# A change to a kernel

A Trainium2 kernel in raw Bass. Each change is traced through the code before it is run; then its result is given, and at the end why.

## The inputs

From the reference program:

~~~python
D_MODEL = 1024
BATCH = 1
SEQ = 256
DEPTH = 2
GRID_W = 64
CTX_LEN = 256
N_MIXERS = 4
ALPHA = (2 * DEPTH) ** 0.25
BETA = (8 * DEPTH) ** -0.25
LN_EPS = 1e-5
SHORT_CONV = 3
MOD_CHUNKS = 6
HY_ORDER = 2
HY_BANDS = 8
HY_EMB = 1 + 2 * HY_BANDS
HY_FILTER_W = 64
HY_TARGET = 1e-2
HY_FAST = 0.3
HY_SLOW = 1.5
RW_HEAD = 64
RW_HEADS = D_MODEL // RW_HEAD
RW_DECAY_LORA = 64
RW_AAA_LORA = 64
RW_GATE_LORA = 160
RW_GN_EPS = 64e-5
SSD_INNER = 2 * D_MODEL
SSD_HEAD = 64
SSD_HEADS = SSD_INNER // SSD_HEAD
SSD_STATE = 128
SSD_GROUPS = 4
SSD_CHUNK = 64
GDN_HEAD = 128
GDN_QK_HEADS = D_MODEL // GDN_HEAD
GDN_V_HEADS = 2 * GDN_QK_HEADS
GDN_CHUNK = 64
FFN_DENSE = 2816
N_EXPERTS = 8
TOP_K = 2
FFN_EXPERT = 3584
F32 = jnp.float32
kernel_name = 'hybrid_hyena_rwkv7_ssd_gdn_moe_trunk'
~~~

The reference program's inputs, by name, type and shape:

~~~text
x: float32 [1, 256, 1024]
c: float32 [1, 1024]
ctx: float32 [1, 256, 1024]
c_ctx: float32 [1024]
mod_w: float32 [2, 1024, 6144]
mod_b: float32 [2, 6144]
ln_g: float32 [2, 2, 1024]
ln_b: float32 [2, 2, 1024]
hy_w_in: float32 [1024, 3072]
hy_b_in: float32 [3072]
hy_conv_w: float32 [3, 3072]
hy_conv_b: float32 [3072]
hy_f_w1: float32 [17, 64]
hy_f_b1: float32 [64]
hy_f_w2: float32 [64, 64]
hy_f_b2: float32 [64]
hy_f_freq: float32 [2, 64]
hy_f_w3: float32 [64, 4096]
hy_decay: float32 [4, 1024]
hy_skip: float32 [2, 1024]
hy_w_out: float32 [1024, 1024]
hy_b_out: float32 [1024]
rw_mu: float32 [6, 1024]
rw_w_rkv: float32 [3, 1024, 1024]
rw_w0: float32 [2, 1024]
rw_w1: float32 [2, 1024, 64]
rw_w2: float32 [2, 64, 1024]
rw_a0: float32 [2, 1024]
rw_a1: float32 [2, 1024, 64]
rw_a2: float32 [2, 64, 1024]
rw_g1: float32 [1024, 160]
rw_g2: float32 [160, 1024]
rw_k_k: float32 [1024]
rw_k_a: float32 [1024]
rw_r_k: float32 [16, 64]
rw_lnx_g: float32 [1024]
rw_lnx_b: float32 [1024]
rw_w_out: float32 [1024, 1024]
ssd_w_in: float32 [1024, 5184]
ssd_conv_w: float32 [3, 3072]
ssd_conv_b: float32 [3072]
ssd_dt_bias: float32 [2, 32]
ssd_A_log: float32 [2, 32]
ssd_d_skip: float32 [32]
ssd_norm_g: float32 [2048]
ssd_w_out: float32 [2048, 1024]
gdn_w_in: float32 [1024, 6208]
gdn_conv_w: float32 [3, 4096]
gdn_dt_bias: float32 [2, 16]
gdn_A_log: float32 [2, 16]
gdn_norm_g: float32 [128]
gdn_w_out: float32 [2048, 1024]
ffn_w13: float32 [1, 1024, 5632]
ffn_w2: float32 [1, 2816, 1024]
moe_router: float32 [1, 1024, 8]
moe_w13: float32 [1, 8, 1024, 7168]
moe_w2: float32 [1, 8, 3584, 1024]
~~~

## The kernel

This version passes the check below. Parts that the changes do not touch are left out, as marked.

~~~python
from contextlib import ExitStack
import math
import numpy as np
import concourse.bass as bass
from concourse import mybir
F32 = mybir.dt.float32
I32 = mybir.dt.int32
U32 = mybir.dt.uint32
ALU = mybir.AluOpType
ACT = mybir.ActivationFunctionType
AXX = mybir.AxisListType.X
P = 128
D = 1024
KT = D // P
SEQ = 256
T = 2 * SEQ
NB = T // P
# ... lines 18 to 25 left out
C = 64
HN = 64
RW_GN_EPS = 64e-5
DECAY = math.exp(-0.5)
GATE_LORA = 160
# ... lines 31 to 37 stand in the diff
ROWS = {}
def _rows():
    at = 0
    for tile, names in enumerate([
# ... lines 42 to 54 left out
def constants():
    f64 = np.float64
    i = np.arange(P)
    ident = np.eye(P)
    mean = np.full((P, P), 1.0 / D)
    same_head = (i[:, None] // HN == i[None, :] // HN).astype(f64)
    common = np.concatenate([ident, mean, same_head, same_head / HN, np.ones((P, P)),
                             np.tile(np.arange(N_EXP), (P, 1)), i[:, None] < i[None, :], np.tile(i, (P, 1))], 1)
    L = SEQ
    t = np.arange(L, dtype=f64)
    w = 2 * np.pi * (np.arange(L) + 0.5) / (2 * L)
    ang = t[:, None] * w[None, :]
    fwd = np.concatenate([np.cos(ang), -np.sin(ang)], 1)
    fwd = fwd.reshape(2, P, 2 * L).transpose(1, 0, 2).reshape(P, -1)
    inv = np.concatenate([np.cos(ang).T, -np.sin(ang).T], 0) / L
    inv = inv.reshape(4, P, L).transpose(1, 0, 2).reshape(P, -1)
    t01 = np.arange(L, dtype=np.float32) / np.float32(max(L - 1, 1))
    bands = np.linspace(1e-4, HY_BANDS - 1, HY_BANDS, dtype=np.float32)
    a32 = (np.float32(2.0 * math.pi / L) * np.arange(L, dtype=np.float32)[:, None] * bands[None, :]).astype(f64)
    feats = np.zeros((P, L))
    feats[:HY_EMB] = np.concatenate([t01[:, None], np.cos(a32), -np.sin(a32)], 1).T
    negt = np.zeros((P, L))
    negt[0] = -t01
    notfirst = (i > 0).astype(f64)[:, None]
    layer0 = np.concatenate([fwd, inv, feats, negt, notfirst], 1)
    row, col = i[:, None], i[None, :]
    block = row // C == col // C
# ... lines 82 to 105 stand in the diff
def _expert_steps():
    pe, act, dve = [], [], []
    for j in range(EJ):
        pe += [f"gate{j}"] + [f"turned{j - 1}"] * (j > 0) + ["shares_turned"] * (j == 4) + [f"up{j}"]
# ... lines 110 to 112 left out
    last = EJ - 1
# ... lines 114 to 120 left out
        self.eng, self.sem, self.n, self.base, self.off = eng, sem, 0, 0, 0
# ... lines 122 to 173 left out
def build(nc, a, out, consts, upto=99, dump=None):
    ctx = ExitStack()
    with ctx, nc.allow_non_contiguous_dma(reason="a few short columns"):
        sems = {}
        def sem(name):
            name = IN_GROUP.get(name, (name,))[0]
            if name not in sems:
                sems[name] = ctx.enter_context(nc.semaphore(name))
            return sems[name]
        arena = ctx.enter_context(nc.sbuf_tensor("arena", [P, 53000], F32))
        bank = [ctx.enter_context(nc.psum_tensor(f"bank{i}", [P, 512], F32)) for i in range(8)]
        at = [0]
        def mark(n=None):
            if n is not None:
                at[0] = n
            return at[0]
        def sb(*shape):
            n = int(np.prod(shape))
            v = arena[:, at[0]:at[0] + n]
            at[0] += n
            assert at[0] <= 53000, at[0]
            if len(shape) == 2:
                v = v.rearrange("p (a b) -> p a b", b=shape[1])
            if len(shape) == 3:
                v = v.rearrange("p (a b c) -> p a b c", b=shape[1], c=shape[2])
            return v
        common = sb(7 * P + N_EXP)
        expert_no = common[:, 5 * P:5 * P + N_EXP]
        before, slot_no = common[:, 5 * P + N_EXP:6 * P + N_EXP], common[:, 6 * P + N_EXP:]
        ident, meanm, heads1, heads64, ones = (common[:, P * j:P * (j + 1)] for j in range(5))
# ... lines 204 to 209 left out
        table = mark()
# ... lines 211 to 239 left out
        mod_rows0 = arena[:, work:work + 6 * D]
        mark(work)
        Hf = sb(FT * T)
        H = Hf.rearrange("p (f t) -> p f t", t=T)
        SQ = sb(KT, T)
        sil = [sb(T), sb(T)]
        rt = [sb(T), sb(T)]
        std, rstd = sb(T), sb(T)
        mod_rows1 = sb(6 * D)
        mark(table)
# ... lines 250 to 257 stand in the diff
        pair_end = mark()
        XK, XV, XR = sb(KT, T), sb(KT, T), sb(KT, SEQ)
        HW, HA, G1a, G1b = sb(T), sb(T), sb(SEQ), sb(SEQ)
        YT = sb(KT, SEQ)
        mark(ring_at)
        lw1, la1, lg1 = sb(KT, P), sb(KT, P), sb(KT, GATE_LORA)
        mark(table + 3400)
# ... lines 265 to 267 left out
        mark(ring_at)
        Kf, KK, KS, Vf, Vt, Rf, Gf = sb(T), sb(T), sb(T), sb(T), sb(NB, P), sb(SEQ), sb(SEQ)
        At, Bt, Kt = ([sb(T), sb(T)] for _ in range(3))
        Rt = [sb(SEQ), sb(SEQ)]
        DC, KD = [sb(8), sb(8)], sb(SEQ)
# ... lines 273 to 286 stand in the diff
        YF, YS, YN = sb(SEQ), sb(SEQ), sb(SEQ)
        assert mark() <= pair_end, (mark(), pair_end)
        mark(table)
# ... lines 290 to 295 left out
        passes = sb(1).bitcast(I32)
# ... lines 297 to 299 left out
        assert mark() <= table + 3400
        mark(xt_at)
# ... lines 302 to 314 left out
        assert mark() <= 53000
        def col(name, j):
# ... lines 317 to 324 left out
        seg = [slice(0, SEQ), slice(SEQ, T)]
        def dcol(name, i):
            tile, first, n = ROWS[name]
            return vec[:, bass.ds(tile * P + first + i, 1)]
        def each4(m):
# ... lines 330 to 335 stand in the diff
            return slice(HN * h, HN * h + HN)
        def waiter(eng, i):
            def w(name, c):
                if name in IN_GROUP:
                    _, n, size = IN_GROUP[name]
                    eng.wait_ge(sem(name), i * 2 * size + (c - 1) * size + n + 1)
                else:
                    eng.wait_ge(sem(name), i * PER[name] + c)
            return w
        def settle(eng):
            eng.sem_inc(sem("settled"), 1)
# ... lines 347 to 353 left out
        def _(sp):
            ld = Ring(sp, w_loaded)
            def load(name, dst, src, n=16):
                sp.dma_start(dst, src).then_inc(sem(name), 16)
# ... lines 358 to 393 left out
            if upto >= 3:
# ... lines 395 to 403 left out
                        s = ld.slot_to_load((sem("out_full"), 8 + m + 1))
                        sp.dma_start(ring[s][:, 0:11 * P].rearrange("p (k n) -> p k n", n=P),
                                     w2[:, g, :, m * P:(m + 1) * P]).then_inc(w_loaded[s], 16)
# ... lines 407 to 414 stand in the diff
                    load("ld_lora", la1[:, :, d * HN:(d + 1) * HN], a["rw_a1"][d].rearrange("(k p) n -> p k n", p=P))
                load("ld_lora", lg1, a["rw_g1"].rearrange("(k p) n -> p k n", p=P))
            if upto >= 5:
# ... lines 418 to 429 left out
            if upto >= 6:
                sp.wait_ge(sem("pair_done"), KT + 1)
# ... lines 432 to 462 left out
        def _(pe):
# ... lines 464 to 487 left out
            for n in range(2):
                for q in range(4):
# ... lines 490 to 496 left out
                    for j in range(2):
                        cs = slice((2 * n + j) * D + half * 512, (2 * n + j) * D + half * 512 + 512)
# ... lines 499 to 655 left out
            if upto >= 5:
                pe.sem_inc(sem("stage_free"), 1)
                pe.wait_ge(sem("lora_taken"), 4)
                pe.wait_ge(sem("ld_table1"), 32)
                with pe.Fori(0, KT) as i:
                    w = waiter(pe, i)
                    mm = pe.matmul
# ... lines 663 to 667 left out
                    for d in range(2):
                        r = hd(d)
                        mm(bank[3 + d][:, :], w2s[r, :], HW[r, :], start=True, stop=True).then_inc(sem("proj"), 1)
                        mm(bank[5 + d][:, :], a2s[r, :], HA[r, :], start=True, stop=True).then_inc(sem("proj"), 1)
# ... lines 672 to 678 left out
                    mm(bank[7][:, 0:SEQ], g2b[0:32, :], G1b[0:32, :], start=False, stop=True).then_inc(sem("proj"), 1)
                    w("k_copied", 1)
                    w("ksq", 1)
                    mm(bank[0][:, :], heads1, KS, start=True, stop=True).then_inc(sem("ksum"), 1)
                    w("v_copied", 1)
                    for b in range(NB):
                        last = pe.transpose(bank[1][:, b * P:(b + 1) * P], Vf[:, b * P:(b + 1) * P], ident)
# ... lines 686 to 694 left out
                    for d in range(2):
                        for j, (src, name) in enumerate(((At, "a_t"), (Bt, "b_t"), (Kt, "k_t"))):
                            w(name, d + 1)
                            if d == 1:
                                (w("z1_ready", 2), w("wu_ready", 2), w("mo_ready", 1), w("nd_ready", 1), w("gt_ready", 1))
                            for b in range(NB):
# ... lines 701 to 761 stand in the diff
                        settle(pe)
# ... lines 763 to 769 stand in the diff
                            for c in range(8):
# ... lines 771 to 789 stand in the diff
                    for st in range(1, 8):
                        for d in range(2):
                            c = CHUNKS[d][st]
                            w("st_ready", 2 * (st - 1) + d + 1)
                            settle(pe)
                            if st < 7:
                                for h in range(2):
                                    last = mm(bank[d][hd(h), 0:C], MO[d][hd(h), c, :], ST[d][hd(h), st, :],
                                              start=True, stop=True)
                                last.then_inc(sem("st_full"), 1)
                            if st >= 4:
                                if st == 4 and d == 0:
                                    w("gt_ready", 2)
                                    settle(pe)
                                x = (c - 4) * C
                                for h in range(2):
                                    last = mm(bank[7][hd(h), x:x + C], ST[d][hd(h), st, :], GT[d][hd(h), x:x + C],
# ... lines 807 to 809 left out
                    mm(bank[2][:, 0:SEQ], heads1, KD, start=True, stop=True).then_inc(sem("bonus_full"), 1)
                    w("y_copied", 1)
                    mm(bank[0][:, 0:SEQ], heads64, YF, start=True, stop=True).then_inc(sem("gn_mean"), 1)
                    w("gn_sq", 1)
                    mm(bank[1][:, 0:SEQ], heads64, YS, start=True, stop=True).then_inc(sem("gn_var"), 1)
                pe.wait_ge(sem("pair_done"), KT + 1)
# ... lines 816 to 826 left out
            if upto >= 7:
                pe.wait_ge(sem("ld_router"), 16)
                pe.wait_ge(sem("u_ready"), 3)
                for tt in range(2):
                    cs = slice(SEQ + tt * P, SEQ + tt * P + P)
# ... lines 832 to 934 left out
        def _(act):
# ... lines 936 to 940 left out
            for k in range(KT):
                act.wait_ge(pe_x, k + 1)
                act.copy(XT[:, k, :], bank[1 + k % 4][:, :]).then_inc(sem("x_taken"), 1)
# ... lines 944 to 961 left out
            def modulation(layer):
                dst = [mod_rows0, mod_rows1][layer]
                act.sem_inc(sem("mod_taken"), 6)
                def round_(c0, j):
                    act.wait_ge(sem("mod_full"), c0 + j + 1 + 24 * layer)
                    b = (ring_start[layer] + j) % RN
                    act.copy(dst[0:2, bass.ds((c0 + j) * 256, 256)], bank[b][0:2, 0:256]).then_inc(sem("mod_taken"), 1)
# ... lines 969 to 972 left out
            def layer_norm(n, layer, j, width=T):
# ... lines 974 to 979 left out
                for k in range(KT):
                    act.wait_ge(sem("ln_scaled"), 8 * (n - 1) + k + 1)
                    act.activation(XT[:, k, cols], XT[:, k, cols], ACT.Identity,
                                   bias=col("ln_b", (2 * layer + j) * KT + k)).then_inc(sem("ln_done"), 1)
            if upto >= 2:
                for m in range(24):
# ... lines 986 to 988 left out
                    act.activation(pad[m % 2][:, :, 1:SEQ + 1], bank[m % 4][:, :].rearrange("p (s t) -> p s t", s=2),
                                   ACT.Identity, bias=col("hy_b_in", m)).then_inc(sem("proj_taken"), 1)
# ... lines 991 to 1007 left out
            if upto >= 4:
# ... lines 1009 to 1011 left out
                act.copy(HA, bank[1][:, :]).then_inc(sem("lora_taken"), 1)
# ... lines 1013 to 1015 left out
            if upto >= 5:
                with act.Fori(0, KT) as i:
# ... lines 1018 to 1020 left out
                    act.copy(Kf, bank[0][:, :]).then_inc(sem("k_copied"), 1)
# ... lines 1022 to 1029 left out
                    act.copy(Rf, bank[2][:, 0:SEQ]).then_inc(sem("r_copied"), 1)
                    w("proj", 7)
                    act.copy(Vf, bank[1][:, :]).then_inc(sem("v_copied"), 1)
                    w("proj", 8)
                    act.copy(Gf, bank[7][:, 0:SEQ]).then_inc(sem("g_copied"), 1)
# ... lines 1035 to 1037 left out
                    act.copy(Vt, b4(1)).then_inc(sem("vt_ready"), 1)
                    for d in range(2):
                        w("decayed", d + 1)
                        if d == 1:
                            w("k_t", 1)
                            w("r_t", 1)
# ... lines 1044 to 1047 left out
                    for d in range(2):
                        w("tr_full", 3 * d + 1)
                        for h in range(2):
                            if d == 1:
                                w("wu_full", h + 1)
                            act.copy(Q[h][:, :, 0:C], b4(2)[:, :, hd(h)]).then_inc(sem("q_ready"), 1)
                        w("tr_full", 3 * d + 2)
                        if d == 1:
                            w("n_full", 1)
# ... lines 1057 to 1076 stand in the diff
                    act.activation(YS, YN, ACT.Square).then_inc(sem("gn_sq"), 1)
                    w("gn_var", 1)
                    act.activation(YS, bank[1][:, 0:SEQ], ACT.Sqrt, bias=eps[:, 1:2]).then_inc(sem("gn_std"), 1)
            if upto >= 6:
                layer_norm(3, 1, 0, SEQ)
            if upto >= 7:
                act.wait_ge(sem("tok_full"), 1)
                for tt in range(2):
                    for h in range(2):
                        act.copy(XTOK[:, tt, h * 512:h * 512 + 512], bank[1 + 2 * tt + h][:, :]).then_inc(sem("tok_taken"), 1)
                act.wait_ge(sem("gap"), 1)
                act.activation(w12[:, :, 1:2], w12[:, :, 0:1], ACT.Exp).then_inc(sem("gap_exp"), 1)
                for tt in range(2):
                    for h in range(2):
                        act.wait_ge(sem("tok_full"), 2 if 2 * tt + h < 3 else 3)
                        act.copy(UTOK[:, tt, h * 512:h * 512 + 512], bank[(5, 6, 7, 1)[2 * tt + h]][:, :])\
                            .then_inc(sem("tok_taken"), 1)
                for n in range(6):
                    act.wait_ge(sem("row_full"), 4 * n + 4)
                    row = (rowG, rowg, rowb)[n // 2]
                    act.copy(row[:, (n % 2) * 512:(n % 2) * 512 + 512], bank[2 + n][:, :]).then_inc(sem("row_taken"), 1)
# ... lines 1098 to 1102 left out
                def copy_hidden(j, item):
                    step(act, "expert_products", f"turned{j}", item)
                    act.copy(HT[j % 2].rearrange("p a b -> p (a b)"), bank[6][:, :]).then_inc(sem("expert_copies"), 1)
# ... lines 1106 to 1132 left out
        def _(pool):
            for n in range(2):
                for q in range(4):
# ... lines 1136 to 1140 left out
                    cs = slice(half * 512, half * 512 + 512)
                    pool.tensor_tensor(kcs[:, 0, tt, cs], pr[0], pr[1], ALU.add).then_inc(sem("pool_taps"), 1)
                    pool.tensor_tensor(kcs[:, 1, tt, cs], pr[0], pr[1], ALU.subtract).then_inc(sem("taps_ready"), 1)
            if upto >= 2:
                for g in range(8):
                    for f in range(2):
# ... lines 1147 to 1151 left out
                        pool.tensor_tensor(Y[:, g % 2, 2 + f, :], pr[2], pr[3], ALU.add)\
# ... lines 1153 to 1156 left out
            if upto >= 5:
                pool.wait_ge(sem("ld_table1"), 32)
                with pool.Fori(0, KT) as i:
                    w = waiter(pool, i)
                    w("kk_raw", 1)
                    pool.tensor_tensor(KS, KK, KK, ALU.mult).then_inc(sem("ksq"), 1)
                    for d in range(2):
                        w("decayed", d + 1)
                        pool.tensor_tensor(SG[d], CS, SG[d], ALU.subtract).then_inc(sem("excl"), 1)
# ... lines 1166 to 1185 stand in the diff
            link(dve.memset(eps[:, 0:1], LN_EPS))
            link(dve.memset(eps[:, 1:2], RW_GN_EPS))
            link(dve.memset(eps[:, 2:3], 1e-6))
# ... lines 1189 to 1196 left out
            for j in range(2):
# ... lines 1198 to 1201 left out
                link(dve.tensor_scalar(arg, bank[5 + j][0:HY_W, 0:SEQ], hcol[0:HY_W, j:j + 1],
                                       hcol[0:HY_W, 2 + j:3 + j], ALU.add, ALU.mult))
# ... lines 1204 to 1228 left out
            def modulation(layer):
# ... lines 1230 to 1233 left out
                ps = bank[6][:, 0:96].rearrange("p (j s) -> p j s", s=2)
# ... lines 1235 to 1260 left out
            def residual(n, layer, gate, bias, b0, streams=(0, 1)):
                for m in range(KT):
                    dve.wait_ge(sem("out_full"), 8 * (n - 1) + m + 1)
                    t = rt[m % 2]
                    for s in streams:
                        g = mv(layer, gate, m, s)
                        ps = bank[b0 + m % 4][:, seg[s]]
# ... lines 1268 to 1272 left out
                    dve.scalar_tensor_tensor(out=XT[:, m, c], in0=XT[:, m, c], scalar=float(ALPHA), in1=t[:, c],
                                             op0=ALU.mult, op1=ALU.add).then_inc(sem("residual_done"), 1)
            if upto >= 2:
# ... lines 1276 to 1280 left out
                for m in range(24):
# ... lines 1282 to 1291 left out
                    dve.scalar_tensor_tensor(out=dst, in0=pd[:, :, 2:SEQ + 2], scalar=col("hy_conv_w", 48 + m), in1=dst,
                                             op0=ALU.mult, op1=ALU.add).then_inc(sem("conv_done"), 1)
                dve.wait_ge(sem("conv_done"), 24)
                def products(n, g):
                    half, s = g // 2, g % 2
                    cs = slice(half * 512, half * 512 + 512)
# ... lines 1298 to 1343 left out
            if upto >= 4:
# ... lines 1345 to 1359 left out
                def mix(dst, j):
                    for k in range(KT):
                        last = dve.scalar_tensor_tensor(out=two(dst[:, k, :]), in0=two(XX[:, k, :]),
                                                        scalar=col("rw_mu", j * KT + k), in1=UP[:, k, :, 1:SEQ + 1],
                                                        op0=ALU.mult, op1=ALU.add)
                    return last
                def mix_x(dst, j):
                    for k in range(KT):
                        last = dve.scalar_tensor_tensor(out=dst[:, k, 0:SEQ], in0=XX[:, k, seg[1]],
                                                        scalar=col("rw_mu", j * KT + k), in1=UP[:, k, 1, 1:SEQ + 1],
                                                        op0=ALU.mult, op1=ALU.add)
# ... lines 1371 to 1376 left out
                dve.wait_ge(sem("lora_full"), 2)
                mix_x(XM, 5).then_inc(sem("xm_ready"), 1)
                link(mix_x(XR, 0))
# ... lines 1380 to 1385 stand in the diff
                with dve.Fori(0, KT) as i:
                    w = waiter(dve, i)
                    link.enter(i, DVE_LINKS)
# ... lines 1389 to 1395 left out
                    for d in range(2):
# ... lines 1397 to 1400 left out
                        if d == 0:
                            dve.tensor_tensor_scan(CS, reset[0], SG[0], 0.0, ALU.mult, ALU.add).then_inc(sem("decayed"), 1)
                        else:
                            dve.tensor_tensor_scan(CS[:, ::-1], reset[1][:, ::-1], SG[1][:, ::-1], 0.0, ALU.mult,
                                                   ALU.add).then_inc(sem("decayed"), 1)
# ... lines 1406 to 1416 left out
                        last_col = C - 1 if d == 0 else 0
                        link(dve.tensor_copy(DC[d], EP.rearrange("p (c t) -> p c t", t=C)[:, :, last_col]))
                        dve.tensor_tensor(Rt[d], Rf, EP[:, seg[1]], ALU.mult).then_inc(sem("r_t"), 1)
                        w("e_inv", d + 1)
                        dve.tensor_tensor(Kt[d], Kt[d], EN, ALU.mult).then_inc(sem("k_t"), 1)
                        w("b_raw", d + 1)
                        dve.tensor_tensor(Bt[d], AS[d], EN, ALU.mult).then_inc(sem("b_t"), 1)
                        w("e_excl", d + 1)
                        dve.scalar_tensor_tensor(out=At[d], in0=KK, scalar=-1.0, in1=EX, op0=ALU.mult, op1=ALU.mult)\
                            .then_inc(sem("a_t"), 1)
                        w("b_t", d + 1)
                        w("k_t", d + 1)
                        w("r_t", d + 1)
                        w("a_t", d + 1)
                    link(dve.tensor_tensor(KD, KD, Rf, ALU.mult))
# ... lines 1432 to 1464 stand in the diff
                                                     ALU.add)
                        last.then_inc(sem("mo_ready"), 1)
                        w("n_full", d + 1)
                        for o in range(2):
                            last = dve.tensor_tensor(ND[d][:, o::2, :], c4(o),
                                                     DC[d][:, o::2].unsqueeze(2).to_broadcast([P, 4, C]), ALU.mult)
                        last.then_inc(sem("nd_ready"), 1)
                        w("g_full", d + 1)
                        dve.tensor_tensor(GT[d], bank[6][:, 0:SEQ], Rt[d], ALU.add).then_inc(sem("gt_ready"), 1)
# ... lines 1474 to 1476 left out
                    for st in range(1, 7):
                        for d in range(2):
                            c = CHUNKS[d][st]
                            w("st_full", 2 * (st - 1) + d + 1)
                            dve.scalar_tensor_tensor(out=ST[d][:, st + 1, :], in0=bank[d][:, 0:C], scalar=DC[d][:, c:c + 1],
# ... lines 1482 to 1494 left out
                    dve.tensor_tensor(YT.rearrange("p k t -> p (k t)")[:, bass.ds(i * SEQ, SEQ)], YN, Gf, ALU.mult)\
                        .then_inc(sem("pair_done"), 1)
# ... lines 1497 to 1501 left out
            if upto >= 7:
# ... lines 1503 to 1535 left out
                dve.tensor_scalar(passes, most, float(P), 1.0, ALU.is_gt, ALU.add).then_inc(sem("passes_ready"), 1)
# ... lines 1537 to 1543 left out
                for n in range(24):
# ... lines 1545 to 1548 left out
                    dve.tensor_scalar(diag[n % 2], ident, c_, None, ALU.mult).then_inc(sem("diag_ready"), 1)
# ... lines 1550 to 1553 left out
                with dve.Fori(0, n_passes) as p:
                    with dve.Fori(0, N_EXP) as e:
# ... lines 1556 to 1573 left out
                        for o in range(4):
# ... lines 1575 to 1577 left out
                            dve.tensor_tensor(sums, sums, bank[o][:, :], ALU.add).then_inc(sem("expert_vectors"), 1)
# ... lines 1579 to 1587 left out
                for tt in range(2):
# ... lines 1589 to 1592 left out
                    dve.tensor_tensor(o, o, rowb, ALU.add).then_inc(sem("final"), 1)
# ... lines 1594 to 1598 left out
def kernel(**inputs):
# ... lines 1600 to 1607 left out
    consts = []
    for n, v in enumerate(constants()):
        arrays[f"const_{n}_dram"] = v
        consts.append(nc.dram_tensor(f"const_{n}_dram", v.shape, mybir.dt.from_np(v.dtype), kind="ExternalInput").ap())
# ... lines 1612 to 1615 left out
~~~

## The check

Each version is built for the chip and then run in the instruction-level simulator with its race detector on. The run must end, and the outputs must be finite and agree with the reference within bounds. A version can fail by a data race, a semaphore race, a deadlock, NaN or inf, wrong values, a read of memory that it has not written, or a refusal by the build. The simulator fills memory that was never written with NaN and refuses most reads of bytes that still belong to an earlier tile.

## Change 1, to the kernel above

~~~diff
--- before.py
+++ after.py
@@ -31,7 +31,8 @@
 N_EXP = 8
 FE = 3584
 EJ = FE // 512
-LEVELS = (1, 2, 4, 8, 16, 32)
+QN = 32
+LEVELS = (2, 4, 8, 16)
 RS = 2048
 RN = 6
 ERN = 7
@@ -82,24 +83,26 @@
     lower, upper = block & (col < row), block & (col > row)
     strict = [lower, upper]
     incl_t = [block & (row <= col), block & (row >= col)]
+    in_row, in_col = i[:, None] % QN, np.arange(QN)[None, :]
     def level(b, after_rows):
-        pair = row // (2 * b) == col // (2 * b)
-        r2, c2 = row // b % 2, col // b % 2
+        pair = in_row // (2 * b) == in_col // (2 * b)
+        r2, c2 = in_row // b % 2, in_col // b % 2
         return pair & (r2 == 1) & (c2 == 0) if after_rows else pair & (r2 == 0) & (c2 == 1)
     pos = np.arange(T) % C
     reset = [np.tile(pos != 0, (P, 1)), np.tile(pos != C - 1, (P, 1))]
-    layer1 = np.concatenate([*strict, *incl_t, *reset, (row[:, :] % HN == np.arange(HN)[None, :])], 1)
+    layer1 = np.concatenate([*strict, *incl_t, *reset, row % HN == np.arange(HN)[None, :],
+                             in_row == in_col, in_row > in_col, in_row < in_col, level(1, True), level(1, False)], 1)
     bits = np.concatenate([level(b, a) for b in LEVELS for a in (True, False)], 1)
     return (common.astype(np.float32), layer0.astype(np.float32), layer1.astype(np.float32),
             bits.astype(np.int32))
 PER = dict(proj=8, k_copied=1, sg=2, rate=2, r_copied=1, v_copied=1, g_copied=1, ksq=1, ksum=1, kstd=1,
            vt_full=1, vt_ready=1, decayed=2, excl=2, e_incl=2, e_inv=2, e_excl=2, kk_ready=1, b_raw=2,
-           a_t=2, b_t=2, k_t=2, r_t=2, tr_full=6, q_ready=4, bk_ready=4, sc=16, sc_taken=16, t_reset=4,
+           a_t=2, b_t=2, k_t=2, r_t=2, tr_full=6, q_ready=4, bk_ready=4, sc=12, sc_taken=12, tri_ready=4, off_ready=4,
            y_full=20, y_ready=20, z_full=20, merged=20, z1_full=4, z1_ready=4, wu_full=4, wu_ready=4,
            m_full=2, n_full=2, g_full=2, mo_ready=2, nd_ready=2, gt_ready=2, y_local=2, st_full=12,
            st_ready=14, out_y=1, y_copied=1, gn_mean=1, gn_cent=1, gn_sq=1, gn_var=1, gn_std=1,
            bonus_in=1, bonus_full=1, pair_done=1, kk_raw=1, rate_used=2)
-DVE_LINKS = 12
+DVE_LINKS = 36
 GROUPS = dict(gates=("sg", "rate"), exps=("e_incl", "e_inv", "e_excl"), decayed_all=("r_t", "k_t", "b_t", "a_t"),
               chunk_full=("m_full", "n_full", "g_full", "y_local"), chunk_taken=("mo_ready", "nd_ready", "gt_ready"))
 IN_GROUP = {name: (group, n, len(names)) for group, names in GROUPS.items() for n, name in enumerate(names)}
@@ -250,8 +253,9 @@
         strict, incl_t = [sb(P), sb(P)], [sb(P), sb(P)]
         reset = [sb(T), sb(T)]
         eye64 = sb(HN)
-        bits = [[sb(P).bitcast(I32) for _ in range(2)] for _ in LEVELS]
-        bits_at = mark() - len(LEVELS) * 2 * P
+        eye32, strict32, join1 = sb(QN), [sb(QN), sb(QN)], [sb(QN), sb(QN)]
+        bits_at = mark()
+        bits = [[sb(QN).bitcast(I32) for _ in range(2)] for _ in LEVELS]
         mark(work)
         UP = sb(KT, 2, SEQ + 2)
         XX, XM = sb(KT, T), sb(KT, T)
@@ -273,14 +277,12 @@
         SG, AS = [sb(T), sb(T)], [sb(T), sb(T)]
         CS, EP, EN, EX = sb(T), sb(T), sb(T), sb(T)
         Btok, Ktok = sb(NB, P), sb(NB, P)
-        Aab = [sb(NB, P) for _ in range(2)]
+        App, Aoff, TMp, TTp, Yp = ([sb(NB, QN) for _ in range(2)] for _ in range(5))
         AakT = [sb(NB, P) for _ in range(2)]
         ARR = [sb(NB, P) for _ in range(2)]
-        TM = [sb(NB, P) for _ in range(2)]
-        TT = [sb(NB, P) for _ in range(2)]
-        Yb = [sb(NB, P) for _ in range(2)]
+        TT = [[sb(NB, P) for _ in range(2)] for _ in range(2)]
         Q = [sb(NB, P) for _ in range(2)]
-        WU = TM
+        WU = [[t[d].rearrange("p (b c) -> p b c", c=P) for t in (At, Kt)] for d in range(2)]
         MO, ND = [sb(8, C) for _ in range(2)], [sb(8, C) for _ in range(2)]
         GT = [sb(SEQ) for _ in range(2)]
         ST = [sb(8, C) for _ in range(2)]
@@ -330,6 +332,13 @@
             return m.unsqueeze(1).to_broadcast([P, 4, P])
         def b4(b):
             return bank[b][:, :].rearrange("p (b c) -> p b c", b=4)
+        def each4q(m):
+            return m.unsqueeze(1).to_broadcast([m.shape[0], NB, QN])
+        def quarter(q):
+            return slice(QN * q, QN * q + QN)
+        def packed(b):
+            return bank[b][:, 0:P].rearrange("p (b c) -> p b c", b=NB)
+        JOINED = (4, 6)
         def c4(b):
             return bank[b][:, 0:4 * C].rearrange("p (b c) -> p b c", b=4)
         def hd(h):
@@ -407,8 +416,8 @@
                 load_mod(1)
             if upto >= 4:
                 sp.wait_ge(sem("long_taken"), 32)
-                load("ld_table1", arena[:, table:table + 4 * P + 2 * T + HN], consts[2])
-                load("ld_table1", arena[:, bits_at:bits_at + len(LEVELS) * 2 * P].bitcast(I32), consts[3])
+                load("ld_table1", arena[:, table:bits_at], consts[2])
+                load("ld_table1", arena[:, bits_at:bits_at + len(LEVELS) * 2 * QN].bitcast(I32), consts[3])
                 sp.wait_ge(sem("mod_full"), 48)
                 for d in range(2):
                     load("ld_lora", lw1[:, :, d * HN:(d + 1) * HN], a["rw_w1"][d].rearrange("(k p) n -> p k n", p=P))
@@ -701,61 +710,78 @@
                                 last = pe.transpose(bank[2 + j][:, b * P:(b + 1) * P], src[d][:, b * P:(b + 1) * P], ident)
                             last.then_inc(sem("tr_full"), 1)
                         w("r_t", d + 1)
-                        for h in range(2):
-                            r = hd(h)
-                            if h == 1:
-                                w("q_ready", 2 * d + 2)
-                                w("bk_ready", 2 * d + 2)
-                            where = [(0, 1, 5, 6), (2, 3, 4, 0)][h]
-                            for kind in range(4):
-                                if h == 1 and kind == 3:
-                                    w("sc_taken", 8 * d + 1)
-                                ps = bank[where[kind]]
+                        for kind in range(3):
+                            for h in range(2):
+                                r = hd(h)
+                                if kind == 2 and h == 0:
+                                    w("q_ready", 2 * d + 2)
+                                    w("bk_ready", 2 * d + 2)
+                                ps = bank[(0, 5, 2)[kind] + h]
                                 for b in range(NB):
                                     cs = slice(b * P, b * P + P)
                                     rs = slice((b % 2) * P, (b % 2) * P + P)
                                     if kind == 0:
                                         lhs, rhs = At[d][r, cs], Bt[d][r, cs]
                                     elif kind == 1:
-                                        lhs, rhs = Bt[d][r, cs], At[d][r, cs]
-                                    elif kind == 2:
                                         lhs, rhs = Kt[d][r, cs], At[d][r, cs]
                                     else:
                                         src = (Bt, Kt)[b // 2][d]
                                         lhs, rhs = src[r, SEQ + rs.start:SEQ + rs.stop], Rt[d][r, rs]
                                     last = mm(ps[:, cs], lhs, rhs, start=True, stop=True)
                                 last.then_inc(sem("sc"), 1)
-                        for lv in range(1, len(LEVELS)):
-                            n0 = 10 * d + 2 * (lv - 1)
+                        for lv in range(len(LEVELS)):
+                            n0 = 10 * d + 2 * lv
                             for h in range(2):
-                                if lv == 1:
-                                    w("sc_taken", 8 * d + 8)
+                                if lv == 0:
+                                    w("tri_ready", 2 * d + h + 1)
+                                    w("off_ready", 2 * d + h + 1)
                                 else:
                                     w("merged", n0 + h - 1)
+                                settle(pe)
                                 for b in range(NB):
-                                    last = mm(bank[h][:, b * P:b * P + P], Aab[h][:, b, :], TT[h][:, b, :],
-                                              start=True, stop=True)
+                                    for q in range(4):
+                                        last = mm(bank[h][quarter(q), b * QN:b * QN + QN], App[h][quarter(q), b, :],
+                                                  TTp[h][quarter(q), b, :], start=True, stop=True)
                                 last.then_inc(sem("y_full"), 1)
+                            if lv == 0:
+                                w("sc_taken", 6 * d + 4)
+                                for h in range(2):
+                                    for b in range(NB):
+                                        last = mm(bank[5][:, (NB * h + b) * C:(NB * h + b + 1) * C], AakT[h][:, b, :],
+                                                  Vt[:, b, hd(h)], start=True, stop=True)
+                                    last.then_inc(sem("z1_full"), 1)
                             for h in range(2):
                                 w("y_ready", n0 + h + 1)
-                                if lv < len(LEVELS) - 1:
-                                    for b in range(NB):
-                                        mm(bank[2 + h][:, b * P:b * P + P], Yb[h][:, b, :], TM[h][:, b, :],
-                                           start=True, stop=True)
+                                settle(pe)
                                 for b in range(NB):
-                                    last = mm(bank[4 + h][:, b * P:b * P + P], TM[h][:, b, :], Yb[h][:, b, :],
+                                    for q in range(4):
+                                        last = mm(bank[JOINED[h]][quarter(q), b * QN:b * QN + QN], Yp[h][quarter(q), b, :],
+                                                  TMp[h][quarter(q), b, :], start=True, stop=True)
+                                last.then_inc(sem("z_full"), 1)
+                        for h in range(2):
+                            w("merged", 10 * d + 7 + h)
+                            settle(pe)
+                            for b in range(NB):
+                                for s_ in range(2):
+                                    late, early = quarter(2 * s_ + 1 - d), quarter(2 * s_ + d)
+                                    last = mm(bank[h][early, b * QN:b * QN + QN], Aoff[h][late, b, :], TTp[h][late, b, :],
                                               start=True, stop=True)
-                                last.then_inc(sem("z_full"), 1)
+                            last.then_inc(sem("y_full"), 1)
+                        for h in range(2):
+                            w("y_ready", 10 * d + 9 + h)
+                            settle(pe)
+                            for b in range(NB):
+                                for s_ in range(2):
+                                    early = quarter(2 * s_ + d)
+                                    last = mm(bank[JOINED[h]][early, b * QN:b * QN + QN], TMp[h][early, b, :],
+                                              Yp[h][early, b, :], start=True, stop=True)
+                            last.then_inc(sem("z_full"), 1)
+                        w("z1_ready", 2 * d + 2)
+                        w("sc_taken", 6 * d + 6)
                         for h in range(2):
                             w("merged", 10 * d + 9 + h)
                             for b in range(NB):
-                                last = mm(bank[h][:, b * C:b * C + C], AakT[h][:, b, :], Vt[:, b, hd(h)],
-                                          start=True, stop=True)
-                            last.then_inc(sem("z1_full"), 1)
-                        for h in range(2):
-                            w("z1_ready", 2 * d + h + 1)
-                            for b in range(NB):
-                                last = mm(bank[2 + h][:, b * P:b * P + P], TT[h][:, b, :], Q[h][:, b, :],
+                                last = mm(bank[2 + h][:, b * P:b * P + P], TT[d][h][:, b, :], Q[h][:, b, :],
                                           start=True, stop=True)
                             last.then_inc(sem("wu_full"), 1)
                         w("wu_ready", 2 * d + 2)
@@ -763,7 +789,7 @@
                         for h in range(2):
                             for c in range(8):
                                 b, r = c // 2, hd(c % 2)
-                                last = mm(bank[4 + c % 2][hd(h), b * C:b * C + C], WU[h][r, b, 0:C], Btok[r, b, hd(h)],
+                                last = mm(bank[4 + c % 2][hd(h), b * C:b * C + C], WU[d][h][r, b, 0:C], Btok[r, b, hd(h)],
                                           start=True, stop=True)
                         last.then_inc(sem("m_full"), 1)
                         for h in range(2):
@@ -771,19 +797,19 @@
                                 b, r = c // 2, hd(c % 2)
                                 mm(bank[c % 2][hd(h), b * C:b * C + C], Ktok[r, b, hd(h)], Vt[r, b, hd(h)],
                                    start=True, stop=False, skip_group_check=True)
-                                last = mm(bank[c % 2][hd(h), b * C:b * C + C], Btok[r, b, hd(h)], WU[h][r, b, C:P],
+                                last = mm(bank[c % 2][hd(h), b * C:b * C + C], Btok[r, b, hd(h)], WU[d][h][r, b, C:P],
                                           start=False, stop=True, skip_group_check=True)
                         last.then_inc(sem("n_full"), 1)
                         for h in range(2):
                             for b in range(2):
-                                last = mm(bank[6][hd(h), b * P:b * P + P], WU[h][:, 2 + b, 0:C], ARR[h][:, b, :],
+                                last = mm(bank[6][hd(h), b * P:b * P + P], WU[d][h][:, 2 + b, 0:C], ARR[h][:, b, :],
                                           start=True, stop=True)
                         last.then_inc(sem("g_full"), 1)
                         for h in range(2):
                             for b in range(2):
                                 mm(bank[7][hd(h), b * P:b * P + P], Vt[:, 2 + b, hd(h)], ARR[h][:, 2 + b, :],
                                    start=(d == 0 and b == 0), stop=False, skip_group_check=True)
-                                last = mm(bank[7][hd(h), b * P:b * P + P], WU[h][:, 2 + b, C:P], ARR[h][:, b, :],
+                                last = mm(bank[7][hd(h), b * P:b * P + P], WU[d][h][:, 2 + b, C:P], ARR[h][:, b, :],
                                           start=False, stop=False, skip_group_check=True)
                         last.then_inc(sem("y_local"), 1)
                     w("mo_ready", 2)
@@ -1057,20 +1083,26 @@
                         act.copy(Btok, b4(3)).then_inc(sem("bk_ready"), 1)
                         w("tr_full", 3 * d + 3)
                         act.copy(Ktok, b4(4)).then_inc(sem("bk_ready"), 1)
-                        for lv in range(1, len(LEVELS)):
-                            for h in range(2):
-                                n = 10 * d + 2 * (lv - 1) + h + 1
-                                w("y_full", n)
-                                if n > 2:
-                                    w("z_full", n - 2)
-                                act.copy(Yb[h], b4(h)).then_inc(sem("y_ready"), 1)
                         for h in range(2):
-                            w("z1_full", 2 * d + h + 1)
-                            act.copy(Q[h][:, :, C:P], bank[h][:, 0:NB * C].rearrange("p (b c) -> p b c", b=NB))\
-                                .then_inc(sem("z1_ready"), 1)
+                            w("sc_taken", 6 * d + h + 1)
+                            for s_ in range(2):
+                                late, early = quarter(2 * s_ + 1 - d), quarter(2 * s_ + d)
+                                last = act.copy(Aoff[h][late, :, :], b4(h)[late, :, early])
+                            last.then_inc(sem("off_ready"), 1)
+                        for n in range(10 * d + 1, 10 * d + 11):
+                            h = (n - 1) % 2
+                            w("y_full", n)
+                            if n > 2:
+                                w("z_full", n - 2)
+                            act.copy(Yp[h], packed(h)).then_inc(sem("y_ready"), 1)
+                            if n == 10 * d + 2:
+                                for g in range(2):
+                                    w("z1_full", 2 * d + g + 1)
+                                    act.copy(Q[g][:, :, C:P], bank[5][:, g * NB * C:(g + 1) * NB * C]
+                                             .rearrange("p (b c) -> p b c", b=NB)).then_inc(sem("z1_ready"), 1)
                         for h in range(2):
                             w("wu_full", 2 * d + h + 1)
-                            act.copy(WU[h], b4(2 + h)).then_inc(sem("wu_ready"), 1)
+                            act.copy(WU[d][h], b4(2 + h)).then_inc(sem("wu_ready"), 1)
                     w("out_y", 1)
                     act.copy(YF, bank[7][:, 0:SEQ]).then_inc(sem("y_copied"), 1)
                     w("gn_cent", 1)
@@ -1166,20 +1198,6 @@
                         w("kk_ready", 1)
                         w("rate_used", d + 1)
                         pool.tensor_tensor(AS[d], KK, AS[d], ALU.mult).then_inc(sem("b_raw"), 1)
-                    for d in range(2):
-                        if d == 1:
-                            w("wu_full", 2)
-                            w("wu_ready", 2)
-                            w("n_full", 1)
-                            w("y_local", 1)
-                            w("g_full", 1)
-                            settle(pool)
-                        else:
-                            w("pair_done", 1)
-                            settle(pool)
-                        for h in range(2):
-                            pool.tensor_copy(TM[h], each4(ident))
-                            pool.tensor_copy(TT[h], each4(ident)).then_inc(sem("t_reset"), 1)
         @block.vector
         def _(dve):
             link = Chain(dve, sem("dve_chain"))
@@ -1380,6 +1398,10 @@
                 tile, first, n = ROWS["rw_k_a"]
                 link(dve.tensor_scalar(one_ka, vec[:, tile * P + first:tile * P + first + n], -1.0, 1.0, ALU.mult, ALU.add))
                 dve.wait_ge(sem("lora_full"), 3)
+                for d in range(2):
+                    for h in range(2):
+                        last = dve.memset(TT[d][h], 0.0)
+                link(last)
                 dve.sem_inc(sem("pair_done"), 1)
             if upto >= 5:
                 dve.wait_ge(sem("ld_table1"), 32)
@@ -1432,33 +1454,43 @@
                     dve.tensor_scalar(KD, KD, dcol("rw_r_k", i), None, ALU.mult).then_inc(sem("bonus_in"), 1)
                     for d in range(2):
                         for h in range(2):
-                            where = [(0, 1, 5, 6), (2, 3, 4, 0)][h]
-                            n = 8 * d + 4 * h
-                            w("sc", n + 1)
-                            if h == 0:
-                                w("t_reset", 2 * d + 2)
-                            settle(dve)
-                            dve.copy_predicated(TM[h], each4(bits[0][d]), b4(where[0]))
-                            dve.tensor_tensor(Aab[h], b4(where[0]), each4(strict[d]), ALU.mult).then_inc(sem("sc_taken"), 1)
-                            w("sc", n + 2)
-                            settle(dve)
-                            dve.copy_predicated(TT[h], each4(bits[0][1 - d]), b4(where[1])).then_inc(sem("sc_taken"), 1)
-                            w("sc", n + 3)
-                            dve.tensor_tensor(AakT[h], b4(where[2]), each4(strict[1 - d]), ALU.mult)\
+                            w("sc", 6 * d + h + 1)
+                            for q in range(4):
+                                r = quarter(q)
+                                last = dve.tensor_tensor(App[h][r, :, :], b4(h)[r, :, r], each4q(strict32[d][r, :]), ALU.mult)
+                            last.then_inc(sem("sc_taken"), 1)
+                            w("sc_taken", 6 * d + h + 1)
+                            link(dve.tensor_tensor(TMp[h], App[h], each4q(join1[d]), ALU.mult))
+                            link(dve.tensor_tensor(TMp[h], TMp[h], each4q(eye32), ALU.add))
+                            dve.transpose(TTp[h].rearrange("p b c -> p (b c)"), TMp[h].rearrange("p b c -> p (b c)"))\
+                                .then_inc(sem("tri_ready"), 1)
+                        for h in range(2):
+                            w("sc", 6 * d + 3 + h)
+                            dve.tensor_tensor(AakT[h], b4(5 + h), each4(strict[1 - d]), ALU.mult)\
                                 .then_inc(sem("sc_taken"), 1)
-                            w("sc", n + 4)
-                            dve.tensor_tensor(ARR[h], b4(where[3]), each4(incl_t[d]), ALU.mult)\
+                        for h in range(2):
+                            w("sc", 6 * d + 5 + h)
+                            dve.tensor_tensor(ARR[h], b4(2 + h), each4(incl_t[d]), ALU.mult)\
                                 .then_inc(sem("sc_taken"), 1)
-                        w("sc_taken", 8 * d + 8)
-                        for lv in range(1, len(LEVELS)):
+                        for lv in range(len(LEVELS)):
                             for h in range(2):
-                                n = 10 * d + 2 * (lv - 1) + h + 1
+                                n = 10 * d + 2 * lv + h + 1
                                 w("z_full", n)
                                 settle(dve)
-                                if lv < len(LEVELS) - 1:
-                                    dve.copy_predicated(TM[h], each4(bits[lv][d]), b4(2 + h))
-                                dve.copy_predicated(TT[h], each4(bits[lv][1 - d]), b4(4 + h)).then_inc(sem("merged"), 1)
-                                w("merged", n)
+                                link(dve.copy_predicated(TMp[h], each4q(bits[lv][d]), packed(JOINED[h])))
+                                dve.transpose(TTp[h].rearrange("p b c -> p (b c)"), TMp[h].rearrange("p b c -> p (b c)"))\
+                                    .then_inc(sem("merged"), 1)
+                        for h in range(2):
+                            w("merged", 10 * d + 7 + h)
+                            for q in range(4):
+                                r = quarter(q)
+                                dve.tensor_copy(TT[d][h][r, :, r], TTp[h][r, :, :])
+                        for h in range(2):
+                            w("z_full", 10 * d + 9 + h)
+                            for s_ in range(2):
+                                late, early = quarter(2 * s_ + 1 - d), quarter(2 * s_ + d)
+                                last = dve.tensor_copy(TT[d][h][early, :, late], packed(JOINED[h])[early, :, :])
+                            last.then_inc(sem("merged"), 1)
                         w("m_full", d + 1)
                         for o in range(2):
                             last = dve.tensor_tensor(MO[d][:, o::2, :], c4(4 + o), eye64.unsqueeze(1).to_broadcast([P, 4, C]),
~~~

### Trace

1. The diff, in order.
- QN = 32. LEVELS becomes (2,4,8,16).
- The constants gain in_row/in_col masks. layer1 grows by eye32, strict32 and join1.
- PER: sc=12, sc_taken=12. tri_ready=4 and off_ready=4 replace t_reset. DVE_LINKS=36.
- SBUF: bits shrink to QN columns. App, Aoff, TMp, TTp and Yp are packed. TT is now kept per d. WU[d] aliases At[d] and Kt[d].
- Helpers: quarter, packed, JOINED=(4,6).
- The two SP table loads are resized.
- PE: scores go to banks 0,1 / 5,6 / 2,3. Packed levels use banks 0,1 and 4,6. z1 moves to bank 5. A last off-diagonal join is added.
- ACT: Aoff copies, ten Yp copies per d, and z1 read out of bank 5.
- Pool: the reset block is removed.
- DVE: TT memset, masks, transposes, merges and the TT assembly.

2. Tables. layer1 has 4·128 + 2·512 + 64 + 32 + 64 + 64 columns. The SBUF side is strict and incl_t (512), reset (1024), eye64 (64), then 32 + 64 + 64, and `bits_at = mark()` follows. `arena[:, table:bits_at]` therefore matches. The bits have 4·2·32 = 256 columns on both sides. Both loads still add 16 to ld_table1, so the waits for 32 hold.

3. Space. Per h, the packed tiles take 5·128 words against the old Aab, TM and Yb at 512 each. Over two h that is 1280 against 3072. TT doubles from 1024 to 2048. The sum, 3328 against 4096, shrinks.

4. Counts per d.
- sc: 3 kinds × 2 = 6. sc_taken: App 2, AakT 2, ARR 2 = 6.
- y_full, y_ready, z_full, merged: 4·2 + 2 = 10 each, so 20 over both d.
- tri_ready 2, off_ready 2, z1_full 2.
- New links: 2·2 + 4·2 = 12 per d. 12 + 24 = 36, equal to DVE_LINKS.

5. Does the algebra hold? For d=0, App holds A inside 32-blocks, and T starts as I + join1 part. y = App^T·TTp = (T·A)^T, and z = Yp^T·TMp = T·A·T. `bits[lv][d]` merges it at b = 2,4,8,16, reaching 32. The last join has Aoff[late] = A[late, early]. y = Aoff^T·T_late^T lies on early partitions. z = T_early^T·Y is the transpose of T_late·A·T_early, and it is written to `TT[d][h][early, :, late]`. For d=1, late and early swap. The DVE transpose acts on 32×32 blocks, and the [128,128] packed view is exactly four such blocks per quadrant. The values are right.

6. Who fills the rest of TT? `dve.memset(TT[d][h], 0.0)` runs once, after lora_full 3, when the PE has finished with the lora weights that share ring_at. Later writes touch the same diagonal and early/late blocks each pair, so the zeros stay.

7. Is WU over At/Kt safe? ACT writes WU[d][h] after wu_full. The PE issues its score reads of At[d], Kt[d] before those matmuls, and the skill page on TensorE says MATMULs complete in program order. The d=1 scores read At[1], Kt[1], so nothing live is lost. The next pair's first writes to them are partly in left-out lines, behind the pair's end.

8. Quarter matmuls: row tile q writes quadrant q. In the join, row tiles 1 and 3 write quadrants 0 and 2. Each bank × quadrant sees one row tile in a phase. Start partitions 0/32/64/96 are the ones the Trainium skill's TensorE page lists. Output is fp32.

9. Banks 0,1. DVE reads bank h into App and raises sc_taken. ACT waits `w("sc_taken", 6 * d + h + 1)` before its own reads of bank h, so the two readers never overlap. The PE writes y there only after tri_ready and off_ready. At lv=1, h=0 it waits merged 10d+1, and bank 0 was freed by y_ready 10d+1. This closes.

10. Banks 4 and 6. Bank 4 held the Ktok transposes and is free by bk_ready 2d+2. Bank 6 held score 6d+4 and is free by sc_taken 6d+4, waited at lv 0 before any z. Reuse at lv=1 comes after merged 10d+1 and 10d+2. At d=1, gt_ready 1 frees bank 6 from g. This closes too.

11. Bank 5. After the lv-0 y matmuls the PE waits sc_taken 6d+4, then loops h. At h=0, four matmuls write columns 0:256 of bank 5 and `last.then_inc(sem("z1_full"), 1)` fires. At h=1, four more write columns 256:512 of the same bank, with no wait between. ACT, after y_full 10d+2 and its Yp[1] copy, runs `w("z1_full", 2 * d + g + 1)`. For g=0, d=0 that is value 1, then `act.copy(Q[g][:, :, C:P], bank[5][:, 0:256])` over all 128 partitions.

12. Is that read ordered against the second group? The bytes are disjoint, but the bank and all four quadrants are shared. y_full 2 is raised before z1 starts, so it does not hold ACT until group 1 is done. y_ready and z_full do not either: ACT's `n > 2` waits come later, and z is issued after z1. ACT is usually idle by then, since the PE has been held for AakT. So the copy for g=0 starts on z1_full 1 while the h=1 matmuls write bank 5. The Trainium skill's PSUM page says that a TensorE write and a ScalarE read of one bank × quadrant collide even at disjoint columns, and that guarding must go by bank. The removed code had z1 for h in bank[h], one bank each. Nothing closes this.

13. Remaining places. n_full and m_full are raised after both groups. WU uses banks 2 and 3 separately, after sc_taken 6d+6 covers ARR. ACT's d=1 Q write waits wu_full h+1. Aoff at d=1 is rewritten after y_full 10. With Pool's resets gone, TMp is rebuilt whole by two DVE multiplies and adds.

14. Weighing. Values, counts and space close. One fault stands: the ACT read of the first half of bank 5 against the PE write of its second half, in the first pair at d=0, on nearly every schedule. The forecast is a PSUM bank conflict. The doubt is whether the detector works by bank or by byte; ACT's sc_taken wait in step 9, needed only for the bank, points to the former.

Verdict before the run: it fails with a data race (chance of passing: 40 in 100).

### Result

The version failed with a data race.

~~~text
PsumBankConflict: PSUM bank conflict (core 0): Activation READ(bank5) and the earlier PE WRITE(bank5) both use PSUM bank 5, partitions 0-31, and nothing orders them: the earlier instruction is PE instruction #1797 and engine Activation is only synchronized with PE instructions through #1793.
Prior Instruction I-2411 :  PE Matmult out=[dt.float32@bank5_set+448:[[512, 128], [1, 64]]] in=[dt.float32@arena_set+15716:[[53000, 128], [1, 64]], dt.float32@arena_set+27444:[[53000, 128], [1, 128]]] start_tensor_calc=True stop_tensor_calc=True tile_size=(128, 128) tile_position=(0, 0)  update:S[z1_full]++1
Current Instruction I-4653 : ACT TensorCopy wait:S[z1_full]>=R[Activation_tmp_4650] out=[dt.float32@arena_set+30708:[[53000, 128], [128, 4], [1, 64]]] in=[dt.float32@bank5_set:[[512, 128], [1, 256]]]  update:S[z1_ready]++1
~~~

## Trying a fix

Steps 11 and 12 found this. PE #1797 (`bank5_set+448`) is the h=1 group's last z1 matmul; Activation, synchronized only through #1793, the h=0 group's last, reads `bank5_set`. The first read has to wait for both groups. No other printed read shows this slip.

~~~diff
--- before.py
+++ after.py
@@ -1097,6 +1097,6 @@
                             act.copy(Yp[h], packed(h)).then_inc(sem("y_ready"), 1)
                             if n == 10 * d + 2:
+                                w("z1_full", 2 * d + 2)
                                 for g in range(2):
-                                    w("z1_full", 2 * d + g + 1)
                                     act.copy(Q[g][:, :, C:P], bank[5][:, g * NB * C:(g + 1) * NB * C]
                                              .rearrange("p (b c) -> p b c", b=NB)).then_inc(sem("z1_ready"), 1)
~~~

With the wait for `2 * d + 2` in front of the loop, both ACT reads of bank 5 follow all eight z1 matmuls. Counts stay unchanged. No cycle forms: PE issues both groups after `sc_taken`, and the next `y_ready` values it needs are already raised. The remaining risk is a fault later in the pair, or in left-out lines, that this stop hid, such as the reuse of `At` and `Kt` as `WU`. Chance of passing: 86 in 100.

The patched version passed the check.

The run confirms that `w("z1_full", 2 * d + 2)` ahead of both reads removes the bank 5 conflict, and that no later fault was hidden behind it in the simulator; the patched version was not run on a chip. The patch cures the fault. It gives up only the overlap of the first `Q` copy with the h=1 z1 matmuls, which the shared bank forbids.

## Why change 1 failed

The deciding rule is in the Trainium skill's PSUM page: a TensorE write and a ScalarE read of one bank and quadrant must be ordered, even at disjoint columns. The earlier kernel gave each z1 group its own `bank[h]`, so a wait per group was enough. On a chip, an overlap of the two raises PSUM_COLLISION (status 1004) and the reader gets mostly wrong data; that overlap was not run here.

The trace in hindsight. Step 12 decided it, on the groundwork of step 11. One side remark of step 14 is false: ACT's sc_taken wait is not needed only for the bank. ACT has no `sc` wait before its Aoff copies, so that wait also orders them behind the PE's score writes; only the choice of sc_taken over sc serves the bank. The recounts agree: 3328 against 4096 words, 12 new links per d, 36 in all, and columns 256 to 511 for the second group. The result settles the doubt of step 14, since the checker reports the conflict by bank and quadrant ("partitions 0-31") and not by byte. Step 6 gives a reason about the wrong bytes: by the printed sizes the lora weights take 3328 words from `ring_at`, while `TT` begins 15376 words after it, so the two do not overlap. Which earlier tile `TT` covers depends on `work` and `ring_at`, which are set in left-out lines. Step 8 describes only the join's y products at d=0: at d=1 row tiles 0 and 2 write quadrants 1 and 3, and the z products stay on the early row tile and quadrant. Each quadrant still gets one row tile in each phase. Step 7 leaned partly on left-out lines. The pass of the patched version supports the place of the memset and the reuse in step 7 in the simulator only.

To carry over. When a change packs outputs that had a PSUM bank each into one bank, check that the reader of the first part is ordered against every write by another engine to the same bank and quadrants, not only against the writes to its own columns.
